# A change to a kernel

A Trainium2 kernel in raw Bass. Each change is traced through the code before it is run; then its result is given, and at the end why.

## The inputs

From the reference program:

~~~python
D_MODEL = 1024
BATCH = 1
SEQ = 256
DEPTH = 2
CTX_LEN = 256
GRID_W = 64
CONV_DIM = 512
CONV_K = 31
NA_HEADS = 8
HEAD_DIM = 64
NA_DIM = NA_HEADS * HEAD_DIM
NA_KH_MAX = 8
NA_KW = 16
ROPE_THETA = 10000.0
FFN_DIM = 2816
FFN_CONV_K = 3
N_BRANCH = 2
EPS = 1e-6
GLU_END = 2 * CONV_DIM
QKV_END = GLU_END + 3 * NA_DIM
IN_DIM = QKV_END + N_BRANCH * D_MODEL
N_MIXERS = 2
SB_HEADS = 16
SB_HEAD_DIM = D_MODEL // SB_HEADS
Q_BLOCK = 128
D_RNN = (D_MODEL * 5) // 4
LRU_BLOCKS = 10
LRU_BLOCK_W = D_RNN // LRU_BLOCKS
CONV_W = 4
LRU_C = 8.0
D_FF = ((8 * D_MODEL // 3 + 127) // 128) * 128
N_SUB = 3
MACARON_W = 0.5
N_SB_LAYERS = (DEPTH + 1) // 2
N_LRU_LAYERS = DEPTH // 2
_drawn_inputs = setup_inputs
def setup_inputs(seed=0):
    out = dict(first_inputs(seed))
    for name, value in second_inputs(seed + 1).items():
        if name != "x":
            out[name + "_2"] = value
    return out
def setup_inputs(seed=0):
    import zlib
    import numpy as np
    out = dict(_drawn_inputs(seed))
    spreads = {}
    factors = {'norm1_g': 8.0,
     'conv_dw_b': 6.096,
     'conv_ln_g': 8.0,
     'conv_ln_b': 8.0,
     'na_rpb': 8.0,
     'norm2_g': 5.443,
     'ffn_dw_b': 4.849,
     'lru_b_r_2': 7.524,
     'lru_b_i_2': 3.331,
     'final_norm_g_2': 2.803}
    for name, (base, spread) in spreads.items():
        noise = np.random.default_rng([zlib.crc32(name.encode()), seed]).standard_normal(out[name].shape)
        drawn = base * np.exp(spread * noise) if base else spread * noise
        out[name] = jnp.asarray(drawn.astype(out[name].dtype))
    for name, factor in factors.items():
        out[name] = (out[name] * factor).astype(out[name].dtype)
    return out
~~~

## The kernel

This version passes the check below. Parts that the changes do not touch are left out, as marked.

~~~python
from contextlib import ExitStack
from dataclasses import dataclass
import numpy as np
import concourse.bass as bass
from concourse import mybir
P = 128
D = 1024
T = 256
DC = D // P
GRID_W = 64
CONV_C, CONV_K = 4, 31
PAD = CONV_K // 2
UW = T + 2 * PAD + 2
HD = 64
NA_H, NA_C = 8, 4
SB_H = 16
FC = 22
FA = 12
RC = 10
LIN = (("x", 0), ("g", 0), ("x", 1), ("x", 2), ("x", 3), ("x", 4), ("g", 1), ("g", 2), ("g", 3), ("g", 4))
LIN_OPEN = {3: (0, 1), 4: (2,), 5: (3,), 6: (4,)}
LRU_PARTS = (range(0, 6), range(6, RC))
SLAB = 16 * P
CONV_PIECES = [0, 6, 10, 14] + [8, 8, 8, 6, 6, 6] + [2, 3, 3] * 2 + [3, 3, 3] * 4
CONV_AT = np.cumsum([0] + CONV_PIECES).tolist()
def conv_taps():
    taps, done, turn = [], [0] * CONV_C, list(range(CONV_C))
    for k, n in enumerate(CONV_PIECES):
        for _ in range(n):
            j = next(c for c in turn if c <= k and done[c] < CONV_K)
            turn.remove(j)
            turn.append(j)
            taps.append((done[j], j))
            done[j] += 1
    assert done == [CONV_K] * CONV_C
    return taps
CONV_TAPS = conv_taps()
LN_AT = 6
HALF = SLAB // 2
EPS = 1e-6
N_MOD_A, N_MOD_B = 6 * D // 256, 9 * D // 256
N_MOD = 2 * N_MOD_A + 2 * N_MOD_B
N_FIRST = 8
N_TWO = 16
FIRST = (0, 4, 1, 5, 2, 6, 3, 7)
N_PE = 22
N_BOTH = N_MOD_A + 8
SERIES = 10
WARM_MM = 14
Y_PARTS = (slice(0, 3), slice(3, 6), slice(6, DC))
TB = T + 2
SB_P = SB_H // 2
LRU_WARM = (8, 3)
SBO_EARLY = 2
ST_AHEAD = 3
F32 = mybir.dt.float32
F32R = mybir.dt.float32r
ALU = mybir.AluOpType
ACT = mybir.ActivationFunctionType
RADD = bass.bass_isa.ReduceOp.add
AXX = mybir.AxisListType.X
NOTHING_LEFT = (N_FIRST,)
AHEAD = N_FIRST + (N_TWO - N_FIRST) // 2 - 1
def param_columns():
    at, n = {}, 0
    sizes = []
    for l in range(2):
        sizes += [(f"b_ada{l}", 48), (f"norm1{l}", 8), (f"norm2{l}", 8), (f"conv_w{l}", CONV_C * CONV_K),
                  (f"conv_b{l}", 4), (f"ln_g{l}", 4), (f"ln_b{l}", 4), (f"ffn_w{l}", 3 * 44), (f"ffn_b{l}", 44),
                  (f"mod_b{l}", 72), (f"norm_b{l}", 24)]
    sizes += [("final_a", 8), ("final_b", 8), ("lru_w", 40), ("lru_b", 10), ("lru_br", 10), ("lru_bi", 10),
              ("lru_lam", 10)]
    for name, k in sizes:
        at[name] = (n, k)
        n += k
    return at, n
PCOL, NPARAM = param_columns()
TCOL = {"ident": (0, 128), "ones": (128, 128), "ntri": (256, 128), "nones": (384, 128), "cos": (512, 256),
        "sin": (768, 256)}
NTAB = 1024
NMASK = 768
@dataclass
class Stage:
    kind: str
    src: tuple
    width: tuple
    bodies: int
    kc: int = 8
    arg: object = None
    mods: int = 0
    mods_from: int = 0
    mods_to: int = 0
    mods_last: int = 0
    turn_end: bool = False
    g0: int = 0
    l0: int = 0
    native: bool = False
    prev: object = None
    m0: int = 0
# ... lines 100 to 112 left out
def build(nc, a):
# ... lines 114 to 118 left out
    def norm(x, kind, l, v, need, dest="h", twice=False, fold=True):
        plan.append(("norm", dict(x=x, kind=kind, l=l, v=v, need=need, dest=dest, twice=twice, folds=fold, spread=False)))
    def attention(l, x):
        early = l == 0 and x == "ctx"
        mods = 2 * early
# ... lines 124 to 134 left out
        stage("out", a[f"w_out{l}"], SLAB, 2, mods=int(early), turn_end=early,
              arg=dict(x=x, kind="a", l=l, v=2, need=l * N_MOD_A + 12))
    def ffn_joint():
        part0 = None
        for part, (j0, n) in enumerate(((0, FA), (FA, FC - FA))):
            stage("upa", a["w_up0"], SLAB, n // 2, mods=1 + part, arg=dict(l=0), joint=True, j0=j0)
            stage("down", a[f"w_down0{part}"], n * P, 4, kc=n, mods=2, mods_last=3 if part else 4, joint=True, part0=part0,
                  arg=dict(x="ctx", kind="a", l=0, v=5, need=N_MOD_A, part=part))
            part0 = plan[-1][1]
    def ffn_a(l, x):
        norm(x, "a", l, 3, l * N_MOD_A + 20)
        stage("upa", a[f"w_up{l}"], SLAB, FC // 2, mods=1, mods_from=1, arg=dict(l=l))
        for part in range(2):
            stage("down", a[f"w_down{l}{part}"], (FA, FC - FA)[part] * P, 4, kc=(FA, FC - FA)[part], mods=int(part == 0),
                  arg=dict(x=x, kind="a", l=l, v=5, need=(l + 1) * N_MOD_A, part=part))
    def ffn_b(l, f, sub, mods=0, down=(0, 0), twice=False):
        base = 2 * N_MOD_A + l * N_MOD_B + 12 * sub
        norm("x", "b", l, 3 * sub, base + 8, twice=twice)
        stage("upb", a[f"w_gu{l}{f}"], SLAB, FC // 2, mods=1, mods_from=1, mods_to=mods)
        for part in range(2):
            stage("down", a[f"w_dn{l}{f}{part}"], (FA, FC - FA)[part] * P, 4, kc=(FA, FC - FA)[part],
                  mods=down[part], arg=dict(x="x", kind="b", l=l, v=3 * sub + 2, need=base + 12, part=part, half=True,
# ... lines 157 to 163 left out
    norm("ctx", "a", 1, 0, N_MOD_A + 8, dest="c")
    stage("q", a["w_k1"], SLAB, 1, arg=dict(dst="kc", rope=False, scale=1.0, conv=None))
    stage("v", a["w_v1"], SLAB, 1, arg=dict(dst="vc", conv=None, heads=NA_H))
    norm("x", "a", 1, 0, N_MOD_A + 8)
# ... lines 168 to 170 left out
    norm("x", "b", 0, 3, 2 * N_MOD_A + 20)
# ... lines 172 to 175 left out
    stage("out", a["w_sbo"], SLAB, 2, arg=dict(x="x", kind="b", l=0, v=5, need=2 * N_MOD_A + 24))
    ffn_b(0, 1, 2, 0, (1, 0))
    ffn_b(1, 0, 0, 0, (1, 0))
    norm("x", "b", 1, 3, 2 * N_MOD_A + N_MOD_B + 20)
    stage("lin", a["w_lin"], SLAB, RC // 2)
    plan.append(("lru", {}))
    stage("down", a["w_lout"], RC * P, 4, kc=RC,
          arg=dict(x="x", kind="b", l=1, v=5, need=2 * N_MOD_A + N_MOD_B + 24, part=2))
# ... lines 184 to 193 left out
    of_kind, seen, before, n_h, n_bias, had_x = {}, {}, None, 0, 0, False
    for what, s in plan:
        if what == "slabs":
            s.g0, s.l0, s.m0, s.e0, s.x0 = g, n_split, m, of_kind.get(s.kind, 0), xn
            n_split += 0 if s.native else 2 * s.bodies
            if s.mods == 1:
                s.mods_to = s.mods_to or s.bodies
                m += s.mods_to - s.mods_from
# ... lines 202 to 222 left out
        else:
# ... lines 224 to 227 left out
            if what == "norm":
# ... lines 229 to 237 left out
                s["row"] = 4 * (s["dest"] == "c")
# ... lines 239 to 243 left out
                elif s["spread"]:
                    waiting = s
                elif s["i"] and not s["fused"]:
# ... lines 247 to 267 left out
    assert m == N_MOD, m
    norms = [s for what, s in plan if what == "norm"]
    for what, s in plan:
        if what == "slabs" and s.norm_i is not None and norms[s.norm_i]["fold"]:
            assert norms[s.norm_i]["need"] <= s.m0, (s.kind, s.m0)
# ... lines 273 to 277 left out
    with ExitStack() as ctx:
        def sb(name, shape, dt=F32):
            return ctx.enter_context(nc.sbuf_tensor(name, shape, dt))
        def sem(name):
            return ctx.enter_context(nc.semaphore(name))
# ... lines 283 to 295 left out
        modraw = sb("modraw", [P, 2, D])
        cact = sb("cact", [P, 2, D])
        ccol = sb("ccol", [P, DC, 32])
        modrow = sb("modrow", [P, 2, T])
        modcol = sb("modcol", [P, 2, 2 * N_MOD])
# ... lines 301 to 314 left out
        dst = {"q": view(0, NA_C, T), "k": view(1024, NA_C, T), "kc": view(3072, NA_C, T),
               "v": view(2048, 2, 512), "vc": view(4096, 2, 512),
               "sbq": view(0, DC, T), "sbk": view(2048, DC, T), "sbv": view(4096, 2, D)}
# ... lines 318 to 338 left out
        mod_spare = view(3072, 2, D)
# ... lines 340 to 349 left out
        mod_first = [e_plain[:, e, DC * k:DC * (k + 1), :].rearrange("p a b -> p (a b)")
                     .rearrange("p (c k) -> p c k", c=2) for e in range(2) for k in range(2)] \
            + [view(3072 + 2 * D * k, 2, D) for k in range(4)]
        mod_next = view(free0 + 2048, 2, D)
# ... lines 354 to 373 left out
            return std_c[:] if n["i"] == 2 else nrm[:, 3, :]
        def ups(s, j):
            return scr_joint if s.joint else scr
        def both(z):
            return z.rearrange("p (v t) -> p v t", v=2)
        def e_joint_part(e, c):
            return e_joint[:, e, c, :, :].rearrange("p v t -> p (v t)")
        def updated_at(s, k, v):
            if not s.joint:
                return s.x0 + k + 1
            if s.arg["part"] == 1 and isinstance(k, int) and k >= DC - 2:
                return s.x0 + 2 * (DC - 2) + 2 * (v == "x") + k - (DC - 2) + 1
            return s.x0 + 2 * k + 1 + (v == "x")
        def ctx_first(s, b):
            return s.joint and s.kind == "down" and s.arg["part"] == 1 and isinstance(b, int) and b == s.bodies - 1
        pb = [ctx.enter_context(nc.psum_tensor(f"bank_pair{k}", [P, 2, 512], F32)) for k in range(2)]
        ps_t = ctx.enter_context(nc.psum_tensor("ps_t", [P, 2, 512], F32))
        ps_o = ctx.enter_context(nc.psum_tensor("ps_o", [P, 2, 512], F32))
        ps_gate, ps_s = pb
        ps_row, ps_turn = [ps_o[:, k, 0:T] for k in range(2)], ps_t[:, 1, 0:T]
        def lane(m):
            return m % 2 if isinstance(m, int) and m < N_FIRST else 0
        def behind(m):
            return 1 if isinstance(m, int) and m < N_FIRST else 0
        def pcol(name, k=0, n=1):
            at = PCOL[name][0] + k
            return par[:, at:at + n]
        def pview(name, k):
            at, n = PCOL[name]
            return par[:, at:at + n].rearrange("p (c k) -> p c k", k=k)
        def table(name):
            at, n = TCOL[name]
            return tab[:, at:at + n]
        raw_in = [[sem(f"raw_in{p}{f}") for f in range(2)] for p in range(2)]
        hi_ready, lo_ready = sem("hi_ready"), sem("lo_ready")
        half_done = sem("half_done")
        ctx_done = sem("ctx_done")
        setup_in = [sem(f"setup_in{k}") for k in range(4)]
# ... lines 412 to 418 stand in the diff
        updated = sem("updated")
        sq_ready, sq_added, sum_ready, log_ready, std_ready = (
            sem(k) for k in ("sq_ready", "sq_added", "sum_ready", "log_ready", "std_ready"))
        norm_ready, hn_hi, hn_lo, hn_plain = sem("norm_ready"), sem("hn_hi"), sem("hn_lo"), sem("hn_plain")
        cols_ready, hp_hi, hp_lo, fix_mul, fix_add = (sem(k) for k in ("cols_ready", "hp_hi", "hp_lo", "fix_mul", "fix_add"))
        sq2_ready, sq2_added, sum2_ready, log2_ready, std2_ready = (
            sem(k) for k in ("sq2_ready", "sq2_added", "sum2_ready", "log2_ready", "std2_ready"))
        norm_out, x_gained = sem("norm_out"), sem("x_gained")
        glu_sig, glu_mul = sem("glu_sig"), sem("glu_mul")
        q_copied, r_copied, q_roped, v_copied = (sem(k) for k in ("q_copied", "r_copied", "q_roped", "v_copied"))
        conv_tap = sem("conv_tap")
        ln_sum, ln_centred, ln_sq, ln_var, ln_ms, ln_std = (sem(f"ln_{k}") for k in
                                                            ("sum", "centred", "sq", "var", "ms", "std"))
        ln_scaled, ln_hi, ln_lo = sem("ln_scaled"), sem("ln_hi"), sem("ln_lo")
        bias_in = [sem("bias_in0"), sem("bias_in1")]
        att_s, att_sum, att_cc, att_max, att_exp, att_inv, att_norm = (sem(f"att_{k}") for k in ("s", "sum", "cc", "max", "exp", "inv",
                                                                                           "norm"))
        att_t, att_tc, att_o, att_hi, att_lo = (sem(f"att_{k}") for k in ("t", "tc", "o", "hi", "lo"))
        gate_copied = sem("gate_copied")
        gm_sig, gm_mul, gm_sum, gm_hi, gm_lo = (sem(f"gm_{k}") for k in ("sig", "mul", "sum", "hi", "lo"))
        up_lin, up_tap, up_silu, up_mul, up_hi, up_lo = (sem(f"up_{k}") for k in
                                                         ("lin", "tap", "silu", "mul", "hi", "lo"))
        upb_side, upb_sum, upb_silu, upb_mul, upb_hi, upb_lo = (sem(f"upb_{k}") for k in
                                                                ("side", "sum", "silu", "mul", "hi", "lo"))
        st_z, st_zm, st_ln, st_sp, st_r, st_v, st_w, st_o, st_hi, st_lo = (
            sem(f"st_{k}") for k in ("z", "zm", "ln", "sp", "r", "v", "w", "o", "hi", "lo"))
        lin_lin, lin_tap, lin_gate = (sem(f"lin_{k}") for k in ("lin", "tap", "gate"))
        lg_in, lru_mm, lru_gates, lru_exp, lru_sq, lru_root, lru_gelu, lru_y, lru_hi, lru_lo = (
            sem(f"lru_{k}") for k in ("lg_in", "mm", "gates", "exp", "sq", "root", "gelu", "y", "hi", "lo"))
        stored, ccol_set, tab_in, warm_set = sem("stored"), sem("ccol_set"), sem("tab_in"), sem("warm_set")
        block = ctx.enter_context(nc.Block())
        def sweep(eng, s, body):
            n = s.bodies
            if s.fold is not None and n > 3 and s.kind != "lin":
                for b in range(2):
                    body(b, b == 0, False)
                with eng.Fori(2, n - 1) as b:
                    body(b, False, False)
                body(n - 1, False, True)
            elif n <= 3 or s.kind == "lin" or s.ahead is not None or s.kind == "down" and (
                    s.arg.get("scaled") or s.joint or s.m0 < 2 * N_MOD_A < s.m0 + s.mods * n):
                for b in range(n):
                    body(b, b == 0, b == n - 1)
            else:
                body(0, True, False)
                with eng.Fori(1, n - 1) as b:
# ... lines 465 to 489 left out
        def last_turn(s, b, p):
            q = s.prev
            if q is not None and q.turn_end and isinstance(b, int) and (b, p) == (0, 0):
                return q.m0 + q.mods * q.bodies - 1
# ... lines 494 to 524 left out
            load(first, 0, 1)
            sp.dma_start(tab[:, 2 * P:NTAB], a["tables"][:, 2 * P:NTAB]).then_inc(tab_in, 16)
            for what, s in plan:
                if what == "norm" and s["twice"]:
                    sp.wait_ge(att_max, NA_H * n_attn)
                    sp.dma_start(masks, a["masks"]).then_inc(masks_in, 16)
                if what != "slabs":
                    continue
                def body(b, is_first, last, s=s):
                    for p in range(2):
                        if not (s is first and is_first):
                            load(s, b, p)
                    if s.kind == "lin" and is_first:
                        sp.dma_start(w_lg, a["w_lg"].rearrange("p (k q m) -> p k q m", k=RC, q=2)).then_inc(lg_in, 16)
                sweep(sp, s, body)
            for f, ks in enumerate(Y_PARTS):
                sp.wait_ge(norm_out, f + 1)
                sp.dma_start(a["y"][:, ks, :], nsq[:, ks, :]).then_inc(stored, 16)
            sp.wait_ge(stored, 16 * len(Y_PARTS))
        @block.gpsimd
        def _(pool):
            def load_mod(m, c, freed, used):
                pool.wait_ge(freed, used)
                nc.gpsimd.dma_start(modraw[:, c, :], a["w_mod"][m, :, D * c:D * (c + 1)]).then_inc(mod_in[c], 16)
            nc.gpsimd.memset(ccol[:], 0.0).then_inc(ccol_set, 1)
            for c in range(2):
                load_mod(N_FIRST, c, first_in[N_FIRST - 1], 16)
            nc.gpsimd.dma_start(res["x"][:], a["x"]).then_inc(setup_in[3], 16)
            nc.gpsimd.dma_start(cact[:].rearrange("p v d -> p (v d)"), a["vectors"][:, 0:2 * D]).then_inc(vec_in[1], 16)
            for m in range(N_FIRST + 1, N_TWO, 2):
                for c in range(2):
                    pool.wait_ge(mod_mm, 2 * N_FIRST if m == N_FIRST + 1 else 2 * m - 3 + c)
                    nc.gpsimd.dma_start(mod_next[:, c, :], a["w_mod"][m, :, D * c:D * (c + 1)])\
                        .then_inc(mod_next_in[c], 16)
                for c in range(2):
                    load_mod(m + 1, c, mod_mm, 2 * m - 1 + c)
            with pool.Fori(N_TWO + 1, N_PE) as m:
                for c in range(2):
# ... lines 563 to 576 stand in the diff
            def link(ins):
                chain[0] += 1
                ins.then_inc(act_chain, 1)
                act.wait_ge(act_chain, chain[0])
            def split_hi(nx, f):
                if nx is None or nx[0].native:
                    return
                s, b, p = nx
                g, w = s.g0 + 2 * b + p, s.width[p] // 2
                act.wait_ge(raw_in[p][f], 16 * (s.g0 // 2) + 16 + 16 * b)
                wait_up(act, half_done, 2 * g - 3 + f)
                nc.scalar.activation(w_hi[:, p, HALF * f:HALF * f + w], raw[:, p, HALF * f:HALF * f + w], ACT.Copy)\
                    .then_inc(hi_ready, 1)
            act.wait_ge(vec_in[0], 16)
            nc.scalar.activation(ccol[:, :, 0:2], ccol[:, :, 0:2], ACT.Silu).then_inc(c_ready, 1)
            def lambda_exp():
                act.wait_ge(setup_in[0], 16)
                link(nc.scalar.activation(small[:, 4, :], pcol("lru_lam", 0, RC), ACT.Abs))
                nc.scalar.activation(small[:, 1, :], small[:, 4, :], ACT.Exp, scale=-1.0).then_inc(c_ready, 1)
            def mod_copy(m):
                act.wait_ge(mod_mm, 2 * m + 2)
                wait_up(act, mod_turn, m - behind(m))
                nc.scalar.activation(modrow[:, lane(m), :], ps_row[lane(m)], ACT.Copy).then_inc(mod_row, 1)
            def mods(s, b, p):
                if s.m0 < N_PE and s.mods == 2:
                    mod_copy(s.m0 + 2 * b + p)
                if s.m0 < N_PE and s.mods == 1 and p == 1:
                    mod_copy(s.m0 + b)
            def do_norm(n):
                i, x = n["i"], res[n["x"]]
                if i == 0:
                    act.wait_ge(eps_set, 1)
                    act.wait_ge(setup_in[2], 16)
                if not (i == 0 or n["fused"]):
                    return
                if i == 0:
                    for m in range(2):
                        mod_copy(m)
# ... lines 615 to 623 left out
                if n["twice"]:
                    nc.scalar.activation(sum2[:, 1, :], ps_t[:, 0, 0:T], ACT.Ln, bias=small[:, 0, 0:1], scale=1.0 / D)\
# ... lines 626 to 641 left out
                elif n["dest"] == "h" or n["i"] == 4:
# ... lines 643 to 647 left out
            def rough_std(n):
# ... lines 649 to 653 left out
                nc.scalar.activation(nrm[:, 2, :], total, ACT.Ln, bias=eps, scale=1.0 / D)\
# ... lines 655 to 657 left out
            def high_parts(n, ks):
                hi = h_pair(n)[0]
                for k in ks:
                    act.wait_ge(norm_ready, DC * n["ih"] + k + 1)
                    nc.scalar.activation(hi[:, k, :], scaled_of(n)[:, k, :], ACT.Identity,
                                         bias=cols[:, n["row"] + 1, k:k + 1]).then_inc(hn_hi, 1)
# ... lines 664 to 686 left out
            def prologue(s, b, p, last, folded):
                if s.joint and s.after is not None and isinstance(b, int) and (b, p) == (0, 0):
                    prepare(split_hi, s, b, p, last, True)
                elif not folded:
                    prepare(split_hi, s, b, p, last, ahead_by_one(s, b, p))
                elif p == 0:
# ... lines 693 to 781 left out
            def do_gate(s):
# ... lines 783 to 794 left out
                for h in range(NA_H + 2):
                    if h < NA_H:
# ... lines 797 to 810 left out
                        for t in range(2):
                            scores = ps_s[:, t, 0:keys] if is_ctx else att_p[:, h % 2, t, :]
                            ins = nc.scalar.activation(att_p[:, h % 2, t, 0:keys], scores, ACT.Exp,
                                                       bias=small[:, 4 + h % 2, t:t + 1],
                                                       accum_out=small[:, 6 + h % 2, t:t + 1])
# ... lines 816 to 854 left out
                if i == 0:
                    act.wait_ge(vec_in[1], 16)
                    nc.scalar.activation(cact[:], cact[:], ACT.Silu).then_inc(c_ready, 1)
# ... lines 858 to 932 left out
            def do_upa(s):
# ... lines 934 to 941 left out
                def step(b, p, last, has_tail, folded=False):
# ... lines 943 to 960 left out
                def body(b, is_first, last):
                    folded = is_first and s.fold is not None
                    step(b, 0, last, not is_first, folded)
                    step(b, 1, last, True, folded)
# ... lines 965 to 969 left out
                if s.j0:
                    act.wait_ge(vec_in[1], 32)
                    nc.scalar.activation(cact[:, 1, :], cact[:, 1, :], ACT.Silu).then_inc(c_ready, 1)
            def do_upb(s):
                def step(b, p, last, has_tail, folded=False):
# ... lines 975 to 991 left out
                def body(b, is_first, last):
                    step(b, 0, last, not is_first, is_first)
                    step(b, 1, last, True, is_first)
# ... lines 995 to 1008 left out
            def do_lin(s):
# ... lines 1010 to 1037 left out
                def body(b, is_first, last):
                    for p in range(2):
# ... lines 1040 to 1053 left out
                        elif j >= 8:
# ... lines 1055 to 1060 left out
                            decays(1)
                sweep(act, s, body)
            def do_lru(n):
                for k in range(RC):
                    act.wait_ge(lru_y, k + 1)
                    nc.scalar.activation(e_hi[:, k, :], l_gate[:, k, :], ACT.Copy).then_inc(lru_hi, 1)
            kinds = {"glu": do_glu, "q": do_q, "qr": do_q, "v": do_v, "gate": do_gate, "merge": do_merge, "out": do_residual,
                     "down": do_residual,
                     "upa": do_upa, "upb": do_upb, "lin": do_lin}
            others = {"norm": do_norm, "stick": do_stick, "lru": do_lru}
            for what, s in plan:
                kinds[s.kind](s) if what == "slabs" else others[what](s)
        @block.vector
        def _(dve):
            chain = [0]
            def link(ins):
                chain[0] += 1
                ins.then_inc(dve_chain, 1)
                dve.wait_ge(dve_chain, chain[0])
            def split_lo(nx, f):
                if nx is None or nx[0].native:
                    return
                s, b, p = nx
                w = s.width[p] // 2
                at = slice(HALF * f, HALF * f + w)
                dve.wait_ge(hi_ready, 2 * (s.l0 + 2 * b + p) + f + 1)
                nc.vector.tensor_tensor(w_lo[:, p, at], raw[:, p, HALF * f:HALF * f + w], w_hi[:, p, at].bitcast(F32),
                                        ALU.subtract).then_inc(lo_ready, 1)
            def mod_sums(m, nth=None):
                dve.wait_ge(mod_turn, (m if nth is None else nth) + 1)
                groups = ps_turn.rearrange("p (c g v) -> p v c g", c=2, g=4)[:, 0:2]
                nc.vector.tensor_reduce(modcol[:, :, bass.ds(2 * m, 2)], groups, AXX, ALU.add).then_inc(mod_done, 2)
            def mods(s, b, p, is_first=False, last=False):
                if last_turn(s, b, p) is not None:
                    mod_sums(last_turn(s, b, p))
                if s.m0 < N_PE:
                    if s.mods == 2:
                        mod_sums(s.m0 + 2 * b + p - 1)
# ... lines 1099 to 1121 stand in the diff
                link(nc.vector.memset(u_pad[:, :, 0:PAD], 0.0))
                link(nc.vector.memset(u_pad[:, :, PAD + T:UW], 0.0))
            nc.vector.memset(nsq[:, 0, :], 0.0).then_inc(warm_set, 1)
            link(nc.vector.memset(small[:, 0, :], EPS))
            nc.vector.memset(small[:, 0, 1:2], EPS * EPS).then_inc(eps_set, 1)
            def lambda_part(n):
                e_, u_, v_, p_ = small[:, 1, :], small[:, 2, :], small[:, 3, :], small[:, 4, :]
                if n == 0:
                    dve.wait_ge(c_ready, 2)
                    link(nc.vector.tensor_scalar(v_, e_, 2.0, None, ALU.add))
                    link(nc.vector.reciprocal(u_, v_))
                    link(nc.vector.tensor_tensor(u_, u_, e_, ALU.mult))
                    link(nc.vector.tensor_tensor(v_, u_, u_, ALU.mult))
                    link(nc.vector.tensor_scalar(p_, v_, 1.0 / (2 * SERIES + 1), None, ALU.mult))
                elif n <= SERIES // 2:
                    for k in (SERIES + 1 - 2 * n, SERIES - 2 * n):
                        times = v_ if k else u_
                        link(nc.vector.scalar_tensor_tensor(out=p_, in0=p_, scalar=1.0 / (2 * k + 1), in1=times,
                                                            op0=ALU.add, op1=ALU.mult))
                elif n == SERIES // 2 + 1:
                    link(nc.vector.tensor_scalar(u_, pcol("lru_lam", 0, RC), -1.0, 0.0, ALU.mult, ALU.max))
                    link(nc.vector.scalar_tensor_tensor(out=p_, in0=p_, scalar=2.0, in1=u_, op0=ALU.mult, op1=ALU.add))
                else:
                    for k, f in ((2, 8.0), (3, -8.0), (1, -16.0)):
                        link(nc.vector.tensor_scalar(small[:, k, :], p_, f, None, ALU.mult))
            def mod_vector(r, v, out, plus, ks=range(DC), need=None):
                if r["kind"] == "a":
                    base, bcol, w = 48 * r["l"], f"b_ada{r['l']}", 1 if r["x"] == "ctx" else 0
# ... lines 1150 to 1156 stand in the diff
            def first_columns(n, q):
                ks = range(2 * q, 2 * q + 2)
                mod_vector(n, 0, 1, 0.0, ks, 2 * q + 2)
                mod_vector(n, 1, 0, 1.0, ks, 2 * q + 2)
                link(nc.vector.tensor_tensor(cols[:, 0, 2 * q:2 * q + 2], cols[:, 0, 2 * q:2 * q + 2],
                                             pcol("norm10", 2 * q, 2), ALU.mult))
            def newton_rsqrt(ms, rough, t, r):
                link(nc.vector.tensor_tensor(t, ms, rough, ALU.mult))
                link(nc.vector.scalar_tensor_tensor(out=t, in0=t, scalar=-0.5, in1=rough, op0=ALU.mult, op1=ALU.mult))
                link(nc.vector.scalar_tensor_tensor(out=r, in0=t, scalar=1.5, in1=rough, op0=ALU.add, op1=ALU.mult))
            def norm_columns(n):
                kind, l, v = n["kind"], n["l"], n["v"]
                wait_up(dve, hn_hi, DC * n["ih"])
                scale = cols[:, n["row"], :]
                mod_vector(n, v, n["row"] + 1, 0.0)
                mod_vector(n, v + 1, n["row"], 1.0)
                gain = {("a", 0): pcol(f"norm1{l}", 0, 8), ("a", 3): pcol(f"norm2{l}", 0, 8)}[(kind, v)] \
                    if kind == "a" else pcol(f"norm_b{l}", 8 * (v // 3), 8)
                if n["twice"]:
                    link(nc.vector.tensor_tensor(scale, scale, pcol("final_a", 0, 8), ALU.mult))
                ins = nc.vector.tensor_tensor(scale, scale, gain, ALU.mult)
                if n["fold"]:
                    ins.then_inc(cols_ready, 1)
                    dve.wait_ge(cols_ready, n["fo"] + 1)
                else:
                    link(ins)
            def shift_lo(n):
                dve.wait_ge(hp_hi, (DC + 1) * n["fo"] + 1)
                for (ks, hi), (_, lo) in zip(hp_parts(n, 0), hp_parts(n, 1)):
                    ins = nc.vector.tensor_tensor(lo[:, :, T:TB], shift_columns(ks), hi[:, :, T:TB].bitcast(F32),
                                                  ALU.subtract)
                ins.then_inc(hp_lo, 1)
            def scaled_lo(n, k):
                dve.wait_ge(hp_hi, (DC + 1) * n["fo"] + k + 2)
                nc.vector.scalar_tensor_tensor(out=hp(n, 1, k)[:, 0:T], in0=res[n["x"]][:, k, :],
                                               scalar=cols[:, 0, :].unsqueeze(2)[:, k, :],
                                               in1=hp(n, 0, k)[:, 0:T].bitcast(F32), op0=ALU.mult, op1=ALU.subtract)\
                    .then_inc(hp_lo, 1)
# ... lines 1195 to 1199 left out
            def prologue(s, b, p, last, folded):
                if s.joint and s.after is not None and isinstance(b, int) and (b, p) == (0, 0):
                    prepare(split_lo, s, b, p, last, True)
                elif not folded:
                    prepare(split_lo, s, b, p, last, ahead_by_one(s, b, p))
                elif p == 0:
# ... lines 1206 to 1214 left out
            def root(total, out, rough=nrm[:, 1, :], t=nrm[:, 2, :], eps=EPS):
                link(nc.vector.scalar_tensor_tensor(out=t, in0=total, scalar=D * eps, in1=rough, op0=ALU.add,
                                                    op1=ALU.mult))
                link(nc.vector.scalar_tensor_tensor(out=t, in0=t, scalar=-0.5 / D, in1=rough, op0=ALU.mult,
                                                    op1=ALU.mult))
                link(nc.vector.scalar_tensor_tensor(out=out, in0=t, scalar=1.5, in1=rough, op0=ALU.add, op1=ALU.mult))
            def scaled(n, ks):
                x = res[n["x"]]
                for k in ks:
                    nc.vector.scalar_tensor_tensor(out=scaled_of(n)[:, k, :], in0=x[:, k, :],
                                                   scalar=cols[:, n["row"], k:k + 1], in1=std_of(n), op0=ALU.mult,
                                                   op1=ALU.mult).then_inc(norm_ready, 1)
            def low_parts(n, ks):
                hi, lo = h_pair(n)
                for k in ks:
                    dve.wait_ge(hn_hi, DC * n["ih"] + k + 1)
                    nc.vector.scalar_tensor_tensor(out=lo[:, k, :], in0=scaled_of(n)[:, k, :],
                                                   scalar=cols[:, n["row"] + 1, k:k + 1],
                                                   in1=hi[:, k, :].bitcast(F32), op0=ALU.add,
                                                   op1=ALU.subtract).then_inc(hn_lo, 1)
            def add_squares(n, k):
# ... lines 1236 to 1238 left out
                nc.vector.tensor_tensor(sq[:, 0, :], sq[:, 0, :], sq[:, k, :], ALU.add).then_inc(sq_added, 1)
                if n["twice"]:
                    dve.wait_ge(sq2_ready, k + 1)
                    wait_up(dve, sq2_added, k - 1)
                    nc.vector.tensor_tensor(nsq2[:, 0, :], nsq2[:, 0, :], nsq2[:, k, :], ALU.add).then_inc(sq2_added, 1)
# ... lines 1244 to 1261 left out
            def do_norm(n):
# ... lines 1263 to 1274 left out
                elif n["fused"]:
# ... lines 1276 to 1285 left out
                if n["twice"]:
                    dve.wait_ge(sum_ready, i + 1)
                    link(nc.vector.tensor_scalar(sum2[:, 2, :], ps_t[:, 0, 0:T], EPS, None, ALU.mult))
                    nc.vector.tensor_tensor(sum2[:, 0, :], sum2[:, 2, :], ps_t[:, 1, 0:T], ALU.add).then_inc(sum2_ready, 1)
# ... lines 1290 to 1340 left out
            def conv_piece(l, k0, i):
# ... lines 1342 to 1344 left out
                for n in range(n0, n1):
                    t, j = CONV_TAPS[n]
                    o, u = cy[:, j, :], u_pad[:, j, t:t + T]
                    if t == 0:
                        dve.wait_ge(glu_mul, 4 * i + j + 1)
                        ins = nc.vector.tensor_scalar(o, u, w[:, j, 0:1], pcol(f"conv_b{l}", j), ALU.mult, ALU.add)
                    else:
                        dve.wait_ge(conv_tap, base + CONV_TAPS.index((t - 1, j)) + 1)
                        ins = nc.vector.scalar_tensor_tensor(out=o, in0=u, scalar=w[:, j, t:t + 1], in1=o,
                                                             op0=ALU.mult, op1=ALU.add)
                    ins.then_inc(conv_tap, 1)
            def do_q(s):
                r = s.arg
                def body(b, is_first, last):
                    for p in range(2):
# ... lines 1360 to 1366 left out
                        if r["rope"]:
# ... lines 1368 to 1374 left out
                            nc.vector.tensor_tensor(o, o, q_sw, ALU.add).then_inc(q_roped, 1)
# ... lines 1376 to 1381 left out
            def st_softplus(k):
                w, zm = sb_z[:, k % 3, 0], sb_z[:, k % 3, 1]
                dve.wait_ge(st_ln, k + 1)
                nc.vector.scalar_tensor_tensor(out=w, in0=zm, scalar=0.0, in1=w, op0=ALU.max, op1=ALU.add)\
                    .then_inc(st_sp, 1)
            def st_mask(k):
# ... lines 1388 to 1392 left out
                nc.vector.tensor_tensor(sb_z[:, k % 3, 1], ps_t[:, :, 0:384], far, ALU.add).then_inc(st_zm, 1)
            def st_add(k):
                dve.wait_ge(st_r, k + 1)
                nc.vector.tensor_tensor(sb_z[:, k % 3, 1], ps_o[:, :, 0:384], sb_z[:, k % 3, 1], ALU.add)\
# ... lines 1397 to 1421 left out
            def do_gate(s):
# ... lines 1423 to 1431 left out
                for h in range(NA_H + 1):
                    if h < NA_H:
# ... lines 1434 to 1436 left out
                        else:
                            wait_up(dve, att_t, a0 + h - 1)
                            dve.wait_ge(bias_in[h % 2], 16 * (NA_H // 2 * n_["n_bias"] + h // 2 + 1))
                            nc.vector.tensor_tensor(att_p[:, h % 2, :, 0:256], ps_s[:, :, 0:256], bias[:, h % 2, :, :],
                                                    ALU.add).then_inc(att_sum, 1)
# ... lines 1442 to 1467 left out
                    if h == LN_AT + 1:
                        dve.wait_ge(ln_var, i + 1)
                        nc.vector.tensor_scalar(ln_r[:, 0, :], ps_o[:, 1, T:2 * T], 1.0 / width, EPS, ALU.mult, ALU.add)\
# ... lines 1471 to 1493 left out
            def do_merge(s):
                def body(b, is_first, last):
                    for p in range(2):
# ... lines 1497 to 1501 left out
                        for f in range(2):
# ... lines 1503 to 1509 left out
                            nc.vector.tensor_tensor(scr2[:, 0, f, :], scr[:, f, 0, :], scr[:, f, 1, :], ALU.add)\
# ... lines 1511 to 1530 left out
            def gate_columns(r, x0, row=2):
                half = r.get("half")
                wait_up(dve, updated, x0)
                mod_vector(r, r["v"], row, 0.0 if r["kind"] == "a" else 1.0)
# ... lines 1535 to 1540 left out
            def add_product(s, k, j, p, q):
# ... lines 1542 to 1545 left out
                nc.vector.scalar_tensor_tensor(out=x[:, k, :], in0=pb[p][:, q, 0:T],
                                               scalar=cols[:, 2, :].unsqueeze(2)[:, k, :], in1=x[:, k, :],
                                               op0=ALU.mult, op1=ALU.add).then_inc(updated, 1)
            def joint_product(s, k, p, v):
# ... lines 1550 to 1559 left out
                nc.vector.scalar_tensor_tensor(out=x[:, k, :], in0=pb[p][:, q, at:at + T],
                                               scalar=cols[:, 2 if v == "x" else 6, :].unsqueeze(2)[:, k, :],
                                               in1=x[:, k, :], op0=ALU.mult, op1=ALU.add).then_inc(updated, 1)
            def do_down_joint(s):
# ... lines 1564 to 1568 left out
                def body(b, is_first, last):
                    for p in range(2):
# ... lines 1571 to 1589 left out
                        if n is not None:
                            if is_first and p == 1:
                                norm_columns(n)
                            elif not is_first:
# ... lines 1594 to 1659 left out
            def do_upa(s):
# ... lines 1661 to 1673 left out
                def step(b, p, last, has_tail, folded=False):
# ... lines 1675 to 1681 left out
                    for n, (q, left) in enumerate(((0, 1), (1, 1), (0, 0), (1, 0))):
# ... lines 1683 to 1687 left out
                        nc.vector.scalar_tensor_tensor(out=o, in0=i_, scalar=taps[:, c, 0:1] if left else
                                                       taps[:, c, 2:3], in1=o, op0=ALU.mult, op1=ALU.add)\
# ... lines 1690 to 1692 left out
                def body(b, is_first, last):
                    folded = is_first and s.fold is not None
                    step(b, 0, last, not is_first, folded)
                    if not folded:
                        mods(s, b, 0, is_first, last)
                    step(b, 1, last, True, folded)
# ... lines 1699 to 1703 left out
            def do_upb(s):
# ... lines 1705 to 1708 left out
                def step(b, p, last, has_tail, folded=False, with_mods=True):
# ... lines 1710 to 1715 left out
                    if not folded:
                        w = e - 2 * (s.e0 // FC + 1)
                        dve.wait_ge(upb_side, w + 1)
                        nc.vector.tensor_tensor(z, pb[p][:, :, 0:T], z, ALU.add).then_inc(upb_sum, 1)
# ... lines 1720 to 1722 left out
                    if folded:
                        ins = nc.vector.scalar_tensor_tensor(out=scr[:, p, 1, :], in0=z[:, 1, :],
                                                             scalar=cols[:, 3, 2 * p + 1:2 * p + 2],
                                                             in1=scr[:, p, 0, :], op0=ALU.add, op1=ALU.mult)
# ... lines 1727 to 1729 left out
                def body(b, is_first, last, with_mods=True):
                    step(b, 0, last, not is_first, is_first, with_mods)
                    step(b, 1, last, True, is_first, with_mods)
                if s.mods_to == s.bodies:
                    sweep(dve, s, body)
                else:
                    body(0, True, False)
                    body(1, False, False)
                    with dve.Fori(2, s.mods_to) as b:
                        body(b, False, False)
                    with dve.Fori(s.mods_to, s.bodies - 1) as b:
# ... lines 1741 to 1755 left out
            def lru_square(f):
# ... lines 1757 to 1760 left out
                nc.vector.scalar_tensor_tensor(out=l_t[:, at, :], in0=l_a2[:, at, :], scalar=1.0, in1=l_t[:, at, :],
                                               op0=ALU.add, op1=ALU.mult).then_inc(lru_sq, 1)
# ... lines 1763 to 1766 left out
            def lru_scan(f):
                for j in LRU_PARTS[f]:
                    ins = nc.vector.tensor_tensor_scan(l_x[:, j, :], l_r[:, j, :], l_i[:, j, :], 0.0,
                                                       ALU.mult, ALU.add)
# ... lines 1771 to 1784 left out
            def do_lin(s):
                w = pview("lru_w", 4)
                def taps(i, z):
                    for n in range(6):
# ... lines 1789 to 1794 left out
                        nc.vector.scalar_tensor_tensor(out=l_x[:, c, k:T], in0=z[:, f, 0:T - k],
                                                       scalar=w[:, c, 3 - k:4 - k], in1=l_x[:, c, k:T],
                                                       op0=ALU.mult, op1=ALU.add).then_inc(lin_tap, 1)
# ... lines 1798 to 1831 left out
        def _(pe):
# ... lines 1833 to 1838 left out
            def mod_rows(m, tile, halves=(0, 1), arrived=None, came=mod_in):
                for c in halves:
                    if arrived is not None:
                        pe.wait_ge(came[c], arrived)
                    if c == 0:
                        wait_up(pe, mod_row, m - behind(m))
# ... lines 1845 to 1847 left out
                    ins.then_inc(mod_mm, 1)
            def mod_turns(m):
                pe.wait_ge(mod_row, m + 1)
                wait_up(pe, mod_done, 2 * m)
# ... lines 1852 to 1854 left out
                ins.then_inc(mod_turn, 1)
            def mods(s, b, p):
                if last_turn(s, b, p) is not None:
                    mod_turns(last_turn(s, b, p))
                if s.m0 >= N_PE or not s.mods or whole(s) and p == 0:
                    return
                m = s.m0 + (2 * b + p if s.mods == 2 else b)
# ... lines 1862 to 1864 left out
                if s.m0 >= N_TWO:
                    mod_rows(m, modraw, halves, 16 * (m - AHEAD))
                elif (m - N_FIRST) % 2 == 0:
                    mod_rows(m, modraw, halves, 16 * ((m - N_FIRST) // 2 + 1))
# ... lines 1869 to 1909 left out
            for what, s in plan:
# ... lines 1911 to 1918 left out
                elif what == "norm" and s["plain"] is not None:
# ... lines 1920 to 1923 left out
            def free_banks(s, b, p, is_first):
                if s.fold is not None and b_is_one(b):
                    pe.wait_ge(fix_mul, 2 * s.fold["fo"] + p + 1)
                elif not is_first:
                    pe.wait_ge(*freed(s, b - 1, p))
                elif prior[id(s)] is not None:
                    q = prior[id(s)]
                    pe.wait_ge(*freed(q, q.bodies - 1, 1 if q.kind == "gate" else p))
            def half(s, b, p, f, is_first):
# ... lines 1933 to 1962 left out
                else:
                    xs = chunks(s, b, p, f)
                    n, one = len(xs), s.kind == "down"
                    for k, x in enumerate(xs):
# ... lines 1967 to 1969 left out
                        elif s.kind == "gate":
# ... lines 1971 to 2041 left out
            def joint_body(s, b, p, is_first):
# ... lines 2043 to 2056 left out
                elif ctx_first(s, b):
# ... lines 2058 to 2065 left out
                elif s.kind == "down" and is_first:
# ... lines 2067 to 2242 left out
            def do_slabs(s):
                def body(b, is_first, last):
                    for p in range(2):
# ... lines 2246 to 2250 left out
                        elif s.fold is not None and is_first:
# ... lines 2252 to 2254 left out
                        elif s.fold is not None and b_is_one(b) and p == 0:
                            mods(s, b, p)
                            slab_two(s)
                        elif s is first and is_first and p == 0:
                            mods(s, b, p)
                        elif s.after is not None and is_first and p == 0:
                            mods(s, b, p)
                            slab_after_norm(s)
                        elif s.kind == "merge" and is_first and p == 0:
                            merge_first(s)
                        elif s is after_lru and is_first:
                            lout_first(s, p)
                        elif s.kind == "out" and is_first and p == 0:
# ... lines 2268 to 2303 left out
            def do_norm(n):
                if n["i"] == 0:
# ... lines 2306 to 2308 left out
                    pe.wait_ge(c_ready, 1)
# ... lines 2310 to 2405 left out
            for what, s in plan:
                if what == "slabs":
                    (do_gate if s.kind == "gate" else do_slabs)(s)
                elif what != "lru":
# ... lines 2410 to 2452 left out
def _relative_bias(rpb):
    t = np.arange(T)
    row, col = t // GRID_W, t % GRID_W
    start = np.clip(col - 8, 0, GRID_W - 16)
    inside = (col[None, :] >= start[:, None]) & (col[None, :] < start[:, None] + 16)
    dr = row[None, :] - row[:, None] + 7
# ... lines 2459 to 2461 left out
def arrays_of(i):
# ... lines 2463 to 2500 left out
    for m in range(N_PE):
        w = i["w_ada"][m // N_MOD_A][:, 256 * (m % N_MOD_A):256 * (m % N_MOD_A + 1)]
        a["w_mod"][m] = w.reshape(DC, P, 256).transpose(1, 0, 2).reshape(P, 2 * D)
    a["vectors"] = np.ascontiguousarray(np.broadcast_to(np.concatenate([i["c"][0], i["c_ctx"], i["c_2"][0]]), (P, 3 * D)))
# ... lines 2505 to 2524 left out
def kernel(**inputs):
# ... lines 2526 to 2534 left out
    return np.ascontiguousarray(y.transpose(1, 0, 2).reshape(D, T).T).reshape(1, T, D)
~~~

## The check

Each version is built for the chip and then run in the instruction-level simulator with its race detector on. The run must end, and the outputs must be finite and agree with the reference within bounds. A version can fail by a data race, a semaphore race, a deadlock, NaN or inf, wrong values, a read of memory that it has not written, or a refusal by the build. The simulator fills memory that was never written with NaN and refuses most reads of bytes that still belong to an earlier tile. The race detector takes semaphore waits and drains, with what follows from them, as order. Queue order serves between TensorE's matmuls and transposes, except in the row-tile case below; on another engine it does not order a compute instruction's write after an earlier compute instruction's read, whatever the distance. It also counts as data races, when nothing orders them, two engines on one PSUM bank and 32-partition quadrant, reads included; two matmuls from different row tiles of one tiling mode into one bank and quadrant; and two Pool instructions in which different Q7 cores both read or both write the same 16 partitions, the cores being counted from each operand's start partition. A wait on an engine's compute instruction covers its earlier compute instructions. Most reads of SBUF or PSUM bytes last written under another tensor's name are refused, padding included.

## Change 1, to the kernel above

~~~diff
--- before.py
+++ after.py
@@ -412,7 +412,7 @@
         first_in = [sem(f"first_in{k}") for k in range(N_FIRST)]
         mod_in = [sem("mod_in0"), sem("mod_in1")]
         mod_next_in = [sem("mod_next_in0"), sem("mod_next_in1")]
-        mod_mm, mod_row, mod_turn, mod_done = (sem(f"mod_{k}") for k in ("mm", "row", "turn", "done"))
+        mod_mm, mod_row, mod_turn, mod_done, mod_pool = (sem(f"mod_{k}") for k in ("mm", "row", "turn", "done", "pool"))
         vec_in = [sem(f"vec_in{k}") for k in range(2)]
         c_ready, masks_in, eps_set = sem("c_ready"), sem("masks_in"), sem("eps_set")
         dve_chain, act_chain = sem("dve_chain"), sem("act_chain")
@@ -563,14 +563,37 @@
                     load_mod(m, c, mod_mm, 2 * m - 1 + c)
             for c in range(2):
                 load_mod(N_PE, c, mod_mm, 2 * N_PE - 1 + c)
-            with pool.Fori(N_PE + 1, N_BOTH + 4) as m:
-                for c in range(2):
-                    load_mod(m, c, mod_done, 2 * m - 1 + c)
-            pool.wait_ge(mod_done, 2 * N_BOTH)
+            def first_vector(m, v):
+                pool.wait_ge(mod_in[1], 16 * (m - AHEAD))
+                nc.gpsimd.scalar_tensor_tensor(out=modraw[:, 1, :], in0=modraw[:, 1, :], scalar=1.0, in1=cact[:, v, :],
+                                               op0=ALU.mult, op1=ALU.mult,
+                                               accum_out=modcol[:, 0, bass.ds(2 * m + 1, 1)]).then_inc(mod_pool, 1)
+            def both_vectors(m):
+                pool.wait_ge(mod_in[1], 16 * (m - AHEAD))
+                nc.gpsimd.scalar_tensor_tensor(out=mod_spare[:, 1, :], in0=modraw[:, 1, :], scalar=1.0, in1=cact[:, 1, :],
+                                               op0=ALU.mult, op1=ALU.mult,
+                                               accum_out=modcol[:, 1, bass.ds(2 * m + 1, 1)])
+                first_vector(m, 0)
+            def next_block(m):
+                load_mod(m, 1, mod_pool, m - N_PE)
+                load_mod(m, 0, mod_done, 2 * m)
+            pool.wait_ge(c_ready, 3)
+            both_vectors(N_PE)
+            with pool.Fori(N_PE + 1, N_BOTH) as m:
+                next_block(m)
+                both_vectors(m)
+            next_block(N_BOTH)
             nc.gpsimd.dma_start(cact[:, 1, :], a["vectors"][:, 2 * D:3 * D]).then_inc(vec_in[1], 16)
-            with pool.Fori(N_BOTH + 4, N_MOD) as m:
-                for c in range(2):
-                    load_mod(m, c, mod_done, 2 * m - 1 + c)
+            first_vector(N_BOTH, 0)
+            with pool.Fori(N_BOTH + 1, 2 * N_MOD_A) as m:
+                next_block(m)
+                first_vector(m, 0)
+            next_block(2 * N_MOD_A)
+            pool.wait_ge(c_ready, 4)
+            first_vector(2 * N_MOD_A, 1)
+            with pool.Fori(2 * N_MOD_A + 1, N_MOD) as m:
+                next_block(m)
+                first_vector(m, 1)
         @block.scalar
         def _(act):
             chain = [0]
@@ -1099,23 +1122,22 @@
                     if s.mods == 1 and p == whole(s) and not (is_first and s.m0 in NOTHING_LEFT):
                         mod_sums(s.m0 + b - 1)
                 elif s.mods == 2:
-                    for c in range(2):
-                        mod_product(s, s.m0 + 2 * b + p, c)
-                elif s.mods == 1 and not (is_first and s.mods_from):
-                    mod_product(s, s.m0 + b - s.mods_from, p)
-            def mod_product(s, m, p):
+                    mod_product(s, s.m0 + 2 * b + p)
+                elif s.mods == 1 and p == 0 and not (is_first and s.mods_from):
+                    mod_product(s, s.m0 + b - s.mods_from)
+            def mod_product(s, m):
                 at = m if isinstance(m, int) else s.m0
                 second_block = at >= 2 * N_MOD_A
                 dve.wait_ge(c_ready, 4 if second_block else 3)
-                dve.wait_ge(mod_in[p], 16 * (m - AHEAD))
+                dve.wait_ge(mod_in[0], 16 * (m - AHEAD))
                 if at < N_BOTH:
-                    dve.wait_ge(mod_done, 2 * m - 1 + p)
-                    nc.vector.scalar_tensor_tensor(out=mod_spare[:, p, :], in0=modraw[:, p, :], scalar=1.0, in1=cact[:, 1, :],
+                    dve.wait_ge(mod_done, 2 * m)
+                    nc.vector.scalar_tensor_tensor(out=mod_spare[:, 0, :], in0=modraw[:, 0, :], scalar=1.0, in1=cact[:, 1, :],
                                                    op0=ALU.mult, op1=ALU.mult,
-                                                   accum_out=modcol[:, 1, bass.ds(2 * m + p, 1)])
-                nc.vector.scalar_tensor_tensor(out=modraw[:, p, :], in0=modraw[:, p, :], scalar=1.0,
+                                                   accum_out=modcol[:, 1, bass.ds(2 * m, 1)])
+                nc.vector.scalar_tensor_tensor(out=modraw[:, 0, :], in0=modraw[:, 0, :], scalar=1.0,
                                                in1=cact[:, int(second_block), :], op0=ALU.mult, op1=ALU.mult,
-                                               accum_out=modcol[:, 0, bass.ds(2 * m + p, 1)]).then_inc(mod_done, 1)
+                                               accum_out=modcol[:, 0, bass.ds(2 * m, 1)]).then_inc(mod_done, 2)
             def pad_edges(s):
                 if s.prev is not None and s.prev.kind == "v":
                     dve.wait_ge(half_done, 2 * s.g0)
@@ -1150,7 +1172,10 @@
                 else:
                     base, bcol, w = 96 + 72 * r["l"], f"mod_b{r['l']}", 0
                 k, n = ks.start, len(ks)
-                dve.wait_ge(mod_done, 2 * (r["need"] if need is None else need))
+                blocks = r["need"] if need is None else need
+                dve.wait_ge(mod_done, 2 * blocks)
+                if blocks > N_PE:
+                    dve.wait_ge(mod_pool, blocks - N_PE)
                 src = modcol[:, w, base + 8 * v + k:base + 8 * v + k + n]
                 link(nc.vector.scalar_tensor_tensor(out=cols[:, out, k:k + n], in0=src, scalar=plus,
                                                     in1=pcol(bcol, 8 * v + k, n), op0=ALU.add, op1=ALU.add))
~~~

### Trace

**Step 1. Hunks in order.**
- Semaphores: `mod_pool` is added.
- Pool program: blocks m ≥ 22 are no longer only loaded. Pool computes half 1 of each block (`modraw[:, 1, :]`, `mod_spare[:, 1, :]`, odd `modcol` columns) and increments `mod_pool`. `next_block` gates half 1 on `mod_pool` and half 0 on `mod_done`. The `cact[:, 1, :]` reload moves to after `next_block(N_BOTH)`.
- Vector `mods`/`mod_product`: only half 0 remains, and `mod_done` rises by 2 per block.
- `mod_vector`: an added wait `mod_pool >= blocks - N_PE`.

**Step 2. Constants.** N_MOD_A = 24, N_MOD_B = 36, N_MOD = 120, N_PE = 22, N_BOTH = 32, AHEAD = 8 + 4 - 1 = 11. Loads into `modraw` per half are block 8, then 10, 12, 14, 16, then 17..21, then 22, which makes 11 loads. `mod_in[c]` is 176 after block 22, and 16 * (22 - 11) = 176. The arrival waits agree.

**Step 3. Does the count of `mod_done` still fit?** `mod_sums` adds 2 for each block 0..21, giving 44. Vector product m then makes it 2m + 2. For m = 23, `load_mod(m, 0, mod_done, 46)` waits for product 22, which is right. For m = 32 the wait is 64, product 31. For m = 119 it is 238, product 118. The vector wait before writing `mod_spare[:, 0]` is `mod_done >= 2 * m`, so the previous product is complete.

**Step 4. Does the count of `mod_pool` fit?** Each `first_vector` adds 1, so block 22 gives 1 and block 119 gives 98. `load_mod(23, 1, mod_pool, 1)` waits for Pool's block 22. `mod_vector` with blocks = 24 waits 2 (blocks 22 and 23), and with blocks = 120 waits 98. Only Pool increments it, so no mixed producer can satisfy a wait early.

**Step 5. Can the two engines block each other?** At m = 23 Pool waits for `mod_pool` 1 (its own finished work) and then for `mod_done` 46, which needs vector product 22. That product needs `mod_in[0]` = 176 and `c_ready` 3, both available. Vector product 23 needs `mod_in[0]` = 192, which follows. For m = 48, `c_ready` 4 needs `vec_in[1]` 32. Its DMA is issued after `next_block(32)`, before Pool's wait. No cycle appears.

**Step 6. Is the `cact[:, 1, :]` reload safe?** Before it, Pool waits `mod_pool >= 10` (Pool's block 31, its last reader of vector 1) and `mod_done >= 64` (vector's product 31). Both readers are finished. `first_vector(32..47, 0)` reads only `cact[:, 0, :]`. Block 48 waits `c_ready` 4 first.

**Step 7. Is the in-place write in `both_vectors` ordered after the preceding read?** The first Pool instruction reads `modraw[:, 1, :]` and the next one writes it, with no wait between that covers the read. The vector code before the change has the same pair, `mod_spare` product then in-place product, also without such a wait, and is accepted. Both Pool operands start at partition 0, so each Q7 core touches only its own 16 partitions. By the stated rule this pair remains a doubtful point: queue order does not cover a write after a read. It is not needed for the verdict below. The output of block m - 1 in `mod_spare[:, 1]` is ordered before block m's by the wait on `mod_pool`.

**Step 8. Are the operands legal on Pool?** All are SBUF and no PSUM is involved, so the rule that GpSimd cannot access PSUM is kept. Whether Pool accepts `scalar_tensor_tensor` with `accum_out`, the Trainium skill does not say. A refusal remains possible but no printed line shows it.

**Step 9. Who else owns `mod_spare[:, 1, :]`, and when?** `mod_spare = view(3072, 2, D)` covers columns 3072..5119, so half 1 is 4096..5119. The table `dst` has `"vc": view(4096, 2, 512)`, which is also 4096..5119. It is exactly the same bytes: the context's attention values. Formerly every write of `mod_spare` was made by Vector at a fixed place in the stage plan, inside `mod_product`, called from a stage that carries mods. That program position protected `vc`. The moved write has only Pool's own waits.

**Step 10. What must be true before Pool's first write there?** `both_vectors(22)` runs after `load_mod(N_PE, 1, mod_mm, 2 * 22)`, meaning PE has consumed block 21, after `mod_in[1] >= 176`, and after `c_ready >= 3`. None of these waits mentions an attention, `att_o` or a `vc` reader.

When does PE finish block 21? In layer 0, `attention(l, x)` gives mods only when `early = l == 0 and x == "ctx"`. The `out` stage of that attention has `mods=int(early)` and `turn_end=early`, and `last_turn` gives the pending block of such a stage, `q.m0 + q.mods * q.bodies - 1`, to `mod_turns`/`mod_sums`, the PE path used below N_PE. So the PE blocks end with the early context attention, and blocks from 22 belong to the following mods-carrying stages, those of `ffn_joint`. The call order in layer 0 is left out. But layer 1 fills `kc` and `vc` from ctx before x is processed, and the early context pass is the one that carries the first blocks, so the layer 0 x attention stands between it and `ffn_joint`, without mods.

`c_ready` 3 comes from `if i == 0: ... cact ... Silu` on Activation, in the first attention, so it does not delay Pool past the x attention either.

**Step 11. Run it.** The context pass writes `vc`. PE finishes block 21 in the context `out` stage and `mod_mm` reaches 44. Pool loads block 22, passes the waits, and writes 1024 products over `view(4096..5119)`. Meanwhile the x attention still has its q, k, v, scores and value products to do, and PE reads `vc` for them. No semaphore joins the Pool write with these reads, so they race, and the context values would also be corrupted. Before the change Vector wrote this half for block 22 only in its `ffn_joint` position, after the x attention.

**Step 12. Later blocks.** Pool's block 23 waits `mod_done` 46, so from there Pool is at most one block ahead of Vector, inside the feed-forward. Before layer 1 refills `vc`, the ctx norm needs 32 blocks and waits `mod_pool >= 10`. That side closes. The exposed write is block 22's.

**Step 13. Weighing.** Semaphore counts, loads and the `cact` reload hold. The certain fault is the unordered Pool write of `mod_spare[:, 1, :]` over live `vc`, which the race detector should report before any value is compared. A build refusal of the Pool instruction is the main rival, and the unprinted stage order is the remaining doubt. The forecast is a data race.

Verdict before the run: it fails with a data race (chance of passing: 12 in 100).

### Result

The version was refused by the build.

~~~text
ValueError: I-1959: Engine Pool is invalid for TensorScalarPtr instruction. Must be DVE. A scalar_tensor_tensor runs only on the Vector engine (DVE), and the compiler refuses the program. Use nc.vector.scalar_tensor_tensor
  line 2557, in kernel: build(nc, aps)
  line 544, in build: @block.gpsimd
  line 581, in _: both_vectors(N_PE)
  line 573, in both_vectors: nc.gpsimd.scalar_tensor_tensor(out=mod_spare[:, 1, :], in0=modraw[:, 1, :], scalar=1.0, in1=cact[:, 1, :],
~~~

## Trying a fix

The build refuses the first `scalar_tensor_tensor` on Pool at `both_vectors(N_PE)`: the message says I-1959, Pool is invalid for TensorScalarPtr. The change moved this form from Vector to Pool, both in `both_vectors` and in `first_vector`, so both must go. Pool needs another product and sum: a `tensor_tensor` multiplication, then ten halving additions from 1024 products to one, each waiting for the last on a new semaphore. Only the last of `first_vector` may raise `mod_pool`. Python ranges keep those waits constant. Step 11 names a second slip: block 22 would write `mod_spare[:, 1, :]`, columns 4096..5119, which are `vc`. Pool has to wait for Vector's product 22, `mod_done` 46, which stands in Vector's own stage order, likely past the attention.

~~~diff
--- before.py
+++ after.py
@@ -416,5 +416,5 @@
         vec_in = [sem(f"vec_in{k}") for k in range(2)]
         c_ready, masks_in, eps_set = sem("c_ready"), sem("masks_in"), sem("eps_set")
-        dve_chain, act_chain = sem("dve_chain"), sem("act_chain")
+        dve_chain, act_chain, pool_chain = sem("dve_chain"), sem("act_chain"), sem("pool_chain")
         updated = sem("updated")
         sq_ready, sq_added, sum_ready, log_ready, std_ready = (
@@ -564,14 +564,22 @@
             for c in range(2):
                 load_mod(N_PE, c, mod_mm, 2 * N_PE - 1 + c)
+            chain = [0]
+            def link(ins):
+                chain[0] += 1
+                ins.then_inc(pool_chain, 1)
+                pool.wait_ge(pool_chain, chain[0])
+            def product_sum(work, v, out):
+                link(nc.gpsimd.tensor_tensor(work, modraw[:, 1, :], cact[:, v, :], ALU.mult))
+                n = D // 2
+                while n > 1:
+                    link(nc.gpsimd.tensor_tensor(work[:, 0:n], work[:, 0:n], work[:, n:2 * n], ALU.add))
+                    n //= 2
+                return nc.gpsimd.tensor_tensor(out, work[:, 0:1], work[:, 1:2], ALU.add)
             def first_vector(m, v):
                 pool.wait_ge(mod_in[1], 16 * (m - AHEAD))
-                nc.gpsimd.scalar_tensor_tensor(out=modraw[:, 1, :], in0=modraw[:, 1, :], scalar=1.0, in1=cact[:, v, :],
-                                               op0=ALU.mult, op1=ALU.mult,
-                                               accum_out=modcol[:, 0, bass.ds(2 * m + 1, 1)]).then_inc(mod_pool, 1)
+                product_sum(modraw[:, 1, :], v, modcol[:, 0, 2 * m + 1:2 * m + 2]).then_inc(mod_pool, 1)
             def both_vectors(m):
                 pool.wait_ge(mod_in[1], 16 * (m - AHEAD))
-                nc.gpsimd.scalar_tensor_tensor(out=mod_spare[:, 1, :], in0=modraw[:, 1, :], scalar=1.0, in1=cact[:, 1, :],
-                                               op0=ALU.mult, op1=ALU.mult,
-                                               accum_out=modcol[:, 1, bass.ds(2 * m + 1, 1)])
+                link(product_sum(mod_spare[:, 1, :], 1, modcol[:, 1, 2 * m + 1:2 * m + 2]))
                 first_vector(m, 0)
             def next_block(m):
@@ -579,6 +587,7 @@
                 load_mod(m, 0, mod_done, 2 * m)
             pool.wait_ge(c_ready, 3)
+            pool.wait_ge(mod_done, 2 * N_PE + 2)
             both_vectors(N_PE)
-            with pool.Fori(N_PE + 1, N_BOTH) as m:
+            for m in range(N_PE + 1, N_BOTH):
                 next_block(m)
                 both_vectors(m)
@@ -586,5 +595,5 @@
             nc.gpsimd.dma_start(cact[:, 1, :], a["vectors"][:, 2 * D:3 * D]).then_inc(vec_in[1], 16)
             first_vector(N_BOTH, 0)
-            with pool.Fori(N_BOTH + 1, 2 * N_MOD_A) as m:
+            for m in range(N_BOTH + 1, 2 * N_MOD_A):
                 next_block(m)
                 first_vector(m, 0)
@@ -592,5 +601,5 @@
             pool.wait_ge(c_ready, 4)
             first_vector(2 * N_MOD_A, 1)
-            with pool.Fori(2 * N_MOD_A + 1, N_MOD) as m:
+            for m in range(2 * N_MOD_A + 1, N_MOD):
                 next_block(m)
                 first_vector(m, 1)
~~~

Pool now runs only plain two-input arithmetic on SBUF operands, and every dependent pair has a wait. Product 22 on Vector needs no Pool result, so waiting for `mod_done` 46 closes no cycle. Vector's product 32 needs a load issued after Pool's block 31, which bounds Pool's last use of `mod_spare`. The risks are an unprinted owner of that scratch between these points, a left-out reader of `modraw` or `modcol`, and the longer Pool program. Chance of passing: 72 in 100.

The patched version passed the check.

The pass confirms that the build takes `tensor_tensor` on Pool and that the check accepts the waits. The patch cures the fault for the check; it was not run on a chip. Block 22 gives up its overlap with Vector's product 22, and the rolled loops become Python ranges. The wait for `mod_done` 46 was not tested alone, so the `vc` race stays unproven; its "likely past the attention" guesses at left-out lines.

## Why change 1 failed

The deciding rule comes from the build's message: an instruction kind has the engines that may issue it, and this one has Vector alone. Operands that all lie in SBUF do not widen that set. Before the change the same products stood in `mod_product` as `nc.vector.scalar_tensor_tensor`, on the one engine that the message allows.

On a chip. The build refuses this version, so no program exists and nothing reaches a chip.

The trace in hindsight. Step 8 met the deciding question, whether Pool accepts `scalar_tensor_tensor` with `accum_out`, and left it open; it settled only that no PSUM is involved. In the printed diff the old code issues this instruction from `nc.vector`, and the change puts it on Pool. Step 13 then ranked a run-time race first, although a refusal by the build comes before any run.

Step 11 states the race over `mod_spare` and `vc` as fact and step 13 calls it certain, yet step 10 had only inferred the order of the layer 0 stages, and the layer 0 stages that would write and read `vc` stand in left-out lines. The overlap at columns 4096 to 5119 holds; the race was never put to a run. The patched version makes Pool wait for Vector's product 22, whose place in the stage plan is as before the change.

Step 7 rightly left the unordered pair as a doubtful point; the Vector pair that it cites supplies no ordering on Pool. In the patched version the `pool_chain` waits order the context product's read of `modraw` before the in-place product overwrites it.

To carry over. When a change moves an instruction to another engine, first ask whether that engine may issue that kind of instruction at all, before tracing semaphores. `scalar_tensor_tensor` is Vector only, while the patched version shows `tensor_tensor` multiplies and adds built on Pool.
